# A change to a kernel

A Trainium2 kernel in raw Bass. Each change is traced through the code before it is run; then its result is given, and at the end why.

## The inputs

From the reference program:

~~~python
D_MODEL = 1024
BATCH = 1
SEQ = 256
DEPTH = 4
N_MIXERS = 3
EPS = 1e-6
D_FF = 2816
CONV_WIDTH = 3
MLA_HEADS = 16
Q_LORA = 256
KV_LORA = 128
QK_NOPE = 64
QK_ROPE = 32
QK_HEAD = QK_NOPE + QK_ROPE
V_HEAD = 64
ROPE_THETA = 10000.0
Q_BLOCK = 128
SG_WIDTH = D_MODEL
SG_GROUPS = 8
SG_CHUNK = 128
N_A = (DEPTH + 2) // 3
N_B = (DEPTH + 1) // 3
N_C = DEPTH // 3
DEPTH_2 = 2
PLE_DIM = 256
NORM_EPS = 1e-6
NEG_INF = -1e30
NUM_BUCKETS = 32
MAX_DISTANCE = 128
A_HEADS = 4
A_HEAD_DIM = 64
A_QBLOCK = 128
B_HEADS = 8
B_GROUPS = 2
B_REP = B_HEADS // B_GROUPS
B_HEAD_DIM = 64
B_CMP_LEN = 32
B_CMP_STRIDE = 16
B_CMP_HIDDEN = 256
B_SEL_BLOCK = 64
B_SEL_TOPK = 16
B_WINDOW = 512
B_QBLOCK = 64
B_SEL_FORCE = 1e6
C_HEADS = 8
C_GROUPS = 2
C_REP = C_HEADS // C_GROUPS
C_HEAD_DIM = 64
C_WINDOW = 128
C_QBLOCK = 128
A_WIDTH = A_HEADS * 2 * A_HEAD_DIM
B_WIDTH = B_HEADS * B_HEAD_DIM
B_KV = B_GROUPS * B_HEAD_DIM
C_WIDTH = C_HEADS * C_HEAD_DIM
C_KV = C_GROUPS * C_HEAD_DIM
def setup_inputs(seed=0):
    out = dict(first_inputs(seed))
    for name, value in second_inputs(seed + 1).items():
        if name != "x":
            out[name + "_2"] = value
    return out
def setup_inputs(seed=0):
    import zlib
    import numpy as np
    out = dict(_drawn_inputs(seed))
    spreads = {}
    factors = {'mla_q_norm': 6.178,
     'mla_kv_norm': 4.372,
     'mla_q_gain': 6.528,
     'mla_k_gain': 6.615,
     'sg_v_norm': 11.225,
     'diff_subln_2': 15.92,
     'nsa_cmp_pos_2': 17.116,
     'swa_sinks_2': 70.241,
     'sg_b': 3.834}
    for name, (base, spread) in spreads.items():
        noise = np.random.default_rng([zlib.crc32(name.encode()), seed]).standard_normal(out[name].shape)
        drawn = base * np.exp(spread * noise) if base else spread * noise
        out[name] = jnp.asarray(drawn.astype(out[name].dtype))
    for name, factor in factors.items():
        out[name] = (out[name] * factor).astype(out[name].dtype)
    return out
~~~

## The kernel

This version passes the check below. Parts that the changes do not touch are left out, as marked.

~~~python
from contextlib import ExitStack
import numpy as np
import concourse.bass as bass
from concourse import mybir
ALU = mybir.AluOpType
ACT = mybir.ActivationFunctionType
AX = mybir.AxisListType
F32 = mybir.dt.float32
F32R = mybir.dt.float32r
I32 = mybir.dt.int32
P = 128
TOK = 256
NT = TOK // P
D = 1024
KD = D // P
FF = 2816
EPS = 1e-6
TILE = 2048
RING = 3
# ... lines 20 to 26 stand in the diff
BIG = 3.0e38
DEEP = 4
NORM_FILL = 18
XS = ("ffn", "conv", "mla", "sg", "mix", "ple")
NEG = -1e30
QL, KVL, ROPE, NOPE, VH, QKH, MH = 256, 128, 32, 64, 64, 96, 16
RSQRT_MAGIC = float(0x5F3759DF)
TWO_PI = (6.28125, 0.0019340515136718750, 1.255665914356996e-06)
PI_IN = 3.1415925
C_ID = 0
C_FLIP = 128
C_CAUSAL = 256
C_LOWT = 512
C_CMPOK = 640
C_FREQ = 672
C_KEPT = 688
C_OHREV = C_KEPT
C_OHF = C_OHREV + 768
C_END = C_OHF + 512
ARENA = 15880
G_SGV = 20
G_CONV = 21
G_MISC = 27
G_ROWS = 28
W_AQ, W_AK, W_AV, W_BQ, W_BC, W_BS, W_BW, W_BG = 0, 512, 1024, 1536, 2048, 2304, 2560, 2816
W_CQ, W_CKV, W_G = 2840, 3352, 3608
NCMP = 15
LAM_INIT = [0.8 - 0.6 * float(np.exp(-0.3 * i)) for i in range(2)]
class Seen:
    def __init__(self):
        self.n, self.turn, self.rate, self.before = {}, None, {}, {}
    def next(self, sem, k=1):
        self.n[sem.name] = self.n.get(sem.name, 0) + k
        v = self.n[sem.name]
        if self.turn is not None:
            v = self.turn * self.rate[sem.name] + v
        return v
    def enter(self, turn, rate):
        self.turn, self.rate, self.before = turn, {s.name: r for s, r in rate}, dict(self.n)
    def leave(self, turns):
        for name, r in self.rate.items():
            assert self.n.get(name, 0) - self.before.get(name, 0) == r, (name, r)
            self.n[name] += (turns - 1) * r
        self.turn = None
def full_plan():
    plan = []
    for i in range(4):
        plan += [("norm", 3 * i), ("ffn", 1, i, 0), ("norm", 3 * i + 1)]
        plan += [("conv", i // 3)] if i % 3 == 0 else [("mla",)] if i == 1 else [("sg",)]
        plan += [("norm", 3 * i + 2), ("ffn", 1, i, 1)]
    for part, row in enumerate((8, 9, 11, 2)):
        at = plan.index(("norm", row)) + 1
        plan[at:at] = [("tables", part)]
    for i in range(2):
# ... lines 81 to 83 left out
def build(nc, A, out, plan=None):
    plan = plan or full_plan()
    with ExitStack() as ctx:
        def sb(name, shape, dt=F32):
            return ctx.enter_context(nc.sbuf_tensor(name, shape, dt))
        def sem(name):
            return ctx.enter_context(nc.semaphore(name))
# ... lines 91 to 164 left out
        KC = carve(9472, 2, TOK)
# ... lines 166 to 189 left out
        blocks = [carve(5376 + TILE * i, TILE) for i in range(4)]
        xs = blocks[2].rearrange("p (k n) -> p k n", k=KD)
        S_raw = blocks[3].rearrange("p (i k n) -> p i k n", i=4, k=4)
# ... lines 193 to 203 left out
        acc = [ctx.enter_context(nc.psum_tensor(f"acc{i}", [P, 512], F32)) for i in range(4)]
# ... lines 205 to 213 left out
        lo_ready = sem("lo_ready")
# ... lines 215 to 246 left out
        qk_ready = sem("qk_ready")
        headT_done = sem("headT_done")
        headT_ready = sem("headT_ready")
        scores_done = sem("scores_done")
        nmax_ready = sem("nmax_ready")
        exp_ready = sem("exp_ready")
        rsum_ready = sem("rsum_ready")
        pool_step = sem("pool_step")
        p_ready = sem("p_ready")
        turned = sem("turned")
        pt_ready = sem("pt_ready")
        o_done, oa_done = sem("o_done"), sem("oa_done")
        ohi_ready = sem("ohi_ready")
        olo_ready = sem("olo_ready")
        ws_in = sem("ws_in")
        ws_turned = sem("ws_turned")
        ws_ready = sem("ws_ready")
        v_ready = sem("v_ready")
        z_ready, z_turned = sem("z_ready"), sem("z_turned")
        u_scaled = sem("u_scaled")
        mix_done = sem("mix_done")
        tables_in = sem("tables_in")
        arena_free = sem("arena_free")
        tab_pe = sem("tab_pe")
        tab_dve = sem("tab_dve")
        tab_act = sem("tab_act")
        rv_stored = sem("rv_stored")
        rv_ready = sem("rv_ready")
        u_in = sem("u_in")
        kc2_in = sem("kc2_in")
        blk_ready = sem("blk_ready")
        blkhi_ready = sem("blkhi_ready")
        blklo_ready = sem("blklo_ready")
        hid_turned = sem("hid_turned")
        cmp_done = sem("cmp_done")
        ya_copied = sem("ya_copied")
        ya_ready = sem("ya_ready")
        dense_act, dense_dve = sem("dense_act"), sem("dense_dve")
        rb_done = sem("rb_done")
        ya_turned, ya_hi_ready = sem("ya_turned"), sem("ya_hi_ready")
        merged_ready, merged_turned = sem("merged_ready"), sem("merged_turned")
        ya_squares = sem("ya_squares")
        ya_scale = sem("ya_scale")
        ple_gated, ple_step = sem("ple_gated"), sem("ple_step")
        mhi_ready = sem("mhi_ready")
        mlo_ready = sem("mlo_ready")
        ple_arrived = sem("ple_arrived")
        fin_in = sem("fin_in")
        w2_in = sem("w2_in")
        fin_ready = sem("fin_ready")
        scratch = nc.dram_tensor("bias_rows", (20, 512), F32, kind="Internal").ap()
        tables_ready = sem("tables_ready")
        vn_ready = sem("vn_ready")
        stored = sem("stored")
        block_in = [sem(f"block_in{i}") for i in range(4)]
        scale_done, scale_ready = sem("scale_done"), sem("scale_ready")
        xs_step, S_summed, S_hi_ready, S_lo_ready = sem("xs_step"), sem("S_summed"), sem("S_hi_ready"), sem("S_lo_ready")
        sum_ready = sem("sum_ready")
        p1_ready, c11_gated, fast_step = sem("p1_ready"), sem("c11_gated"), sem("fast_step")
        def kpn(w):
            return w.rearrange("(k p) n -> p k n", p=P)
        def tview(buf, nk, n):
            return buf[:, 0:nk * n].rearrange("p (k n) -> p k n", k=nk)
        def ffn_weights(s):
            _, blk, i, j = s
            if blk == 1:
                return A["ffn_gate"][i, j], A["ffn_up"][i, j], A["ffn_down"][i, j]
            wi = A["ffn1_wi_2" if j == 0 else "ffn2_wi_2"][i]
            wo = A["ffn1_wo_2" if j == 0 else "ffn2_wo_2"][i]
            return wi[:, 0:FF], wi[:, FF:2 * FF], wo
        def up_tile(w, col):
            return (KD, CW, [(slice(None), kpn(w)[:, :, col:col + CW])])
        def query_tile(w, col, j):
            return (KD, CW, [(slice(P * r + 64 * g, P * r + 64 * g + 64),
                              kpn(w)[:, :, col + 256 * g + 64 * (2 * j + r):col + 256 * g + 64 * (2 * j + r) + 64])
                             for r in range(2) for g in range(2)])
        def cols_tile(w, nk, col, n):
            return (nk, n, [(slice(None), kpn(w)[:, :, col:col + n])])
        def paired_tile(w, col, n):
            return (4, n, [((slice(64 * g, 64 * g + 64), slice(None)),
                            w[256 * g:256 * g + 256, col:col + n].rearrange("(k p) n -> p k n", p=64)) for g in range(2)])
        def down_tile(w, row):
            return (2, D, [(slice(None), kpn(w[row:row + 2 * P, :]))])
        fast_stages = [s for i, s in enumerate(plan) if s[0] == "ffn" and plan[i - 1] not in (("tables", 0), ("tables", 1))]
        def blocks_of(s, c):
            wg, wu, _ = ffn_weights(s)
            return [kpn(w[512 * h:512 * h + 512, :])[:, :, FW * c:FW * c + FW] for h in range(2) for w in (wg, wu)]
        def tiles_of(s):
            if s[0] == "ffn":
                wg, wu, wd = ffn_weights(s)
                def wide(w, c):
                    return [cols_tile(w[512 * h:512 * h + 512, :], 4, FW * c, FW) for h in range(2)]
                def tail(h):
                    rows = slice(512 * h, 512 * h + 512)
                    return (4, FW, [(slice(CW * i, CW * i + CW), kpn(w[rows, :])[:, :, FW * NFC:FF])
                                    for i, w in enumerate((wg, wu))])
                if s in fast_stages:
                    downs = [down_tile(wd, FW * (j // 2) + CW * (j % 2)) for j in range(2 * NFC + 1)]
                    def chunk(spacers):
                        b11, b21, t1, b22, t2, t3, t4 = [(4, FW, None, name) for name in BLOCK_OF]
                        return [b11, spacers[0], b21, t1, spacers[1], b22, t2, spacers[2], t3, spacers[3], t4]
                    t = wide(wg, 0) + wide(wu, 0) + wide(wg, 1) + wide(wu, 1) + chunk(downs[0:4])
                    t += wide(wg, 3) + wide(wu, 3) + chunk(downs[4:7] + [tail(0)])
                    return t + [tail(1)] + downs[7:11]
                t = wide(wg, 0)
                for c in range(NFC):
                    t += wide(wu, c) + (wide(wg, c + 1) if c + 1 < NFC else [tail(0), tail(1)])
                    if c:
                        t += [down_tile(wd, FW * (c - 1) + CW * i) for i in range(2)]
                return t + [down_tile(wd, FW * (NFC - 1) + CW * i) for i in range(3)]
            if s[0] == "conv":
                w, wo = A["conv_w_in"][s[1]], A["conv_w_out"][s[1]]
                cg, h = [[[cols_tile(w[512 * k:512 * k + 512, :], 4, D * m + FW * c, FW) for k in range(2)] for c in range(2)]
                         for m in (1, 2)]
# ... lines 361 to 401 left out
        UNITS = [(0, c, h, c == 1) for h in range(4) for c in range(2)]
# ... lines 403 to 420 left out
        KIND, BANKS, TILE_AT, EVICTED, BEFORE = {}, {}, {}, {}, {}
# ... lines 422 to 443 left out
        for j, piece in enumerate(parts_in("g0", "g1", "g2")):
            PIECES.setdefault(5 + j // 2, []).append(piece)
        PIECES[YA_STEP] = parts_in("ck", "ya1", "ya0")
        for j, piece in enumerate(parts_in("b0", "b1", "g3", "g4", "g5", "b2")):
            PIECES.setdefault(YA_STEP + 1 + j // 2, []).append(piece)
        PIECES[STEPS - 2], PIECES[STEPS - 1] = ([piece] for piece in parts_in("b3"))
        PIECES[STEPS] = parts_in("b4", "b5")
        assert ("ya0", 0) in PIECES[YA_STEP]
        assert sorted(PIECES) == list(range(STEPS)) + [STEPS]
        BLOCKS_AFTER = {("q1", 1): 0, ("kk", 1): 1}
        SPLIT_LATER = ("ck", "ya1")
        first = []
        count = 0
        for s in plan:
            first.append(count)
            count += len(tiles_of(s))
        n_tiles = count
        every = [t for s in plan for t in tiles_of(s)]
        used_cols = [t[0] * t[1] for t in every]
        loaded = [n for n, t in enumerate(every) if t[2] is not None]
        slot_of = {n: r % RING for r, n in enumerate(loaded)}
        def source(n):
            return raw[slot_of[n]] if n in slot_of else blocks[BLOCK_OF[every[n][3]]]
        def after(i):
            return next((s for s in plan[i + 1:] if s[0] not in ("norm", "tables")), ("end",))
        block = ctx.enter_context(nc.Block())
        @block.sync
        def _(sp):
            seen = Seen()
            sp.dma_start(x[:], A["x"][0].rearrange("(t p) d -> p t d", p=P)).then_inc(x_in, 16)
            sp.wait_ge(rows_clear, seen.next(rows_clear))
            sp.dma_start(g_rows[0:12, :], A["norm_g"].rearrange("i j d -> (i j) d")).then_inc(gain_in, 16)
            sp.dma_start(g_rows[12:20, :], A["norm_g_2"].rearrange("i j d -> (i j) d")).then_inc(gain_in, 16)
            sp.dma_start(g_rows[G_SGV:G_SGV + 1, :], A["sg_v_norm"]).then_inc(gain_in, 16)
            sp.dma_start(g_rows[G_CONV:G_CONV + 6, :], A["conv_k"].rearrange("i j d -> (i j) d")).then_inc(gain_in, 16)
            sp.dma_start(g_rows[G_MISC:G_MISC + 1, 0:QL], A["mla_q_norm"]).then_inc(gain_in, 16)
            sp.dma_start(g_rows[G_MISC:G_MISC + 1, QL:QL + KVL], A["mla_kv_norm"]).then_inc(gain_in, 16)
            sp.dma_start(g_rows[G_MISC:G_MISC + 1, QL + KVL:QL + KVL + 256],
                          A["diff_subln_2"].rearrange("(o i) d -> o (i d)", o=1)).then_inc(gain_in, 16)
            def slot_free(r):
                if r >= RING:
                    sp.wait_ge(lo_ready, loaded[r - RING] + 1)
            def load(r):
                slot_free(r)
                n = loaded[r]
                nk, ncol, parts = every[n]
                dst = tview(raw[slot_of[n]], nk, ncol)
                for cols, src in parts:
                    rows, cols = cols if isinstance(cols, tuple) else (slice(None), cols)
                    sp.dma_start(dst[rows, :, cols], src).then_inc(landed[slot_of[n]], 16)
            def load_block(s, c, i):
                sp.dma_start(tview(blocks[i], 4, FW), blocks_of(s, c)[i]).then_inc(block_in[i], 16)
            def blocks_before(s, n0, j):
# ... lines 497 to 503 stand in the diff
                elif j == 15:
                    sp.wait_ge(S_lo_ready, seen.next(S_lo_ready))
                    load_block(s, 2, 3)
# ... lines 507 to 513 stand in the diff
                    load_block(s, 4, 3)
            r = 0
            for s, n0 in zip(plan, first):
                for j in range(len(tiles_of(s))):
                    if s in fast_stages:
                        blocks_before(s, n0, j)
                    if n0 + j in slot_of:
                        load(r)
                        r += 1
            if plan[-1][0] == "final":
                for t in range(NT):
                    sp.wait_ge(fin_ready, seen.next(fin_ready))
                    sp.dma_start(out[0, t * P:(t + 1) * P, :], xn[:, t, :]).then_inc(stored, 16)
                sp.wait_ge(stored, 16 * NT)
            else:
                sp.wait_ge(x_ready, QUARTERS * (1 + sum(s[0] not in ("norm", "tables", "final") for s in plan)))
                sp.dma_start(out[0].rearrange("(t p) d -> p t d", p=P), x[:]).then_inc(stored, 16)
                sp.wait_ge(stored, 16)
        @block.scalar
        def _(act):
            seen = Seen()
            act.dma_start(consts[:], A["consts"][:, 0:C_KEPT]).then_inc(const_in, 16)
            def split_hi(n):
                if n >= n_tiles:
                    return
# ... lines 539 to 545 stand in the diff
                c = used_cols[n]
                nc.scalar.activation(w_hi[n % RING][:, 0:c], source(n)[:, 0:c], ACT.Copy).then_inc(hi_ready, 1)
            def consumed(n):
                act.wait_ge(tile_used, seen.next(tile_used))
                split_hi(n + RING)
            def parts_hi(nk, row, dst=xT_hi, same=None, src=acc):
                for k in range(nk):
                    if k % 2 == 0:
                        act.wait_ge(xT_ready, seen.next(xT_ready))
                    g = gains[:, k, row:row + 1] if same is None else same
                    last = nc.scalar.activation(dst[:, k, :], src[k // 2][:, (k % 2) * TOK:(k % 2 + 1) * TOK],
                                                ACT.Copy, scale=g)
                    if k % 2 or k == nk - 1:
                        last.then_inc(xhi_ready, 1)
            owed = []
            def settle():
                if owed:
                    act.wait_ge(acc_done, seen.next(acc_done, QUARTERS))
                    split_hi(owed.pop() + RING)
            late = []
            def arrive():
                if late:
                    consumed(late.pop(0))
            def mean_squares():
                for t in range(NT):
                    for h in range(2):
                        cols = slice(512 * h, 512 * h + 512)
                        act.wait_ge(x_ready, seen.next(x_ready))
                        nc.scalar.activation(xn[:, t, cols], x[:, t, cols], ACT.Square, scale=float(D) ** -0.5,
                                             accum_out=ss[:, 2 * t + h:2 * t + h + 1]).then_inc(ss_ready, 1)
                    arrive()
                    arrive()
            def norm(row):
                mean_squares()
                settle()
                parts_hi(KD, row)
            starting = [True]
            gated, held = [], []
            def norm_xs(row, tiles_first):
                def square(t):
                    act.wait_ge(x_ready, seen.next(x_ready, 2))
                    nc.scalar.activation(xn[:, t, :], x[:, t, :], ACT.Square, scale=float(D) ** -0.5,
                                         accum_out=ss[:, t:t + 1]).then_inc(ss_ready, 1)
                behind = bool(gated)
                for t in range(NT):
                    if t == 1 and behind:
                        gated.pop()()
                    if t == 1 or not behind:
                        square(t)
                    if t == 0:
                        if tiles_first:
                            arrive()
                        if starting[0]:
                            split_hi(0)
# ... lines 600 to 623 left out
            def ffn(s, n0):
# ... lines 625 to 634 left out
                def hidden_hi(c, banks):
                    for b in range(banks):
                        act.wait_ge(ff_turned, seen.next(ff_turned))
                        src = acc[b] if c == 0 else up[2 + b]
                        nc.scalar.activation(ff_hi[:, c % 2, 2 * b:2 * b + 2, :],
                                             src[:].rearrange("p (k n) -> p k n", k=2), ACT.Copy).then_inc(ff_hi_ready, 1)
                def take(k):
                    nonlocal n
                    for _ in range(k):
# ... lines 644 to 658 left out
            def ffn_fast(s, n0):
# ... lines 660 to 670 left out
                def hidden_hi(c, banks):
                    for b in range(banks):
                        act.wait_ge(ff_turned, seen.next(ff_turned))
                        src = acc[b] if c == 0 else up[2 + b]
                        nc.scalar.activation(ff_hi[:, c % 2, 2 * b:2 * b + 2, :],
                                             src[:].rearrange("p (k n) -> p k n", k=2), ACT.Copy).then_inc(ff_hi_ready, 1)
# ... lines 677 to 880 left out
            def mix(s, n0):
# ... lines 882 to 885 left out
                def dense(name, part):
                    done = tile_end(name, part)
                    if done is not None:
                        act.wait_ge(tile_used, seen.next(tile_used))
                        used.append(n0 + done)
# ... lines 891 to 917 left out
                for j in range(STEPS):
# ... lines 919 to 924 left out
                    for u in (2 * j, 2 * j + 1):
                        if u < NU:
                            br, kind, h, _ = UNITS[u]
# ... lines 928 to 931 left out
                    if 0 <= j - 3 and UNITS[2 * j - 5][3]:
                        br, _, h, _ = UNITS[2 * j - 5]
# ... lines 934 to 951 left out
                def merged_hi(c):
                    for b in range(2):
                        act.wait_ge(merged_turned, seen.next(merged_turned))
                        src = up[2 * (1 - c) + b][:].rearrange("p (k n) -> p k n", k=2)
                        nc.scalar.activation(ff_hi[:, c, 2 * b:2 * b + 2, :], src, ACT.Copy).then_inc(mhi_ready, 1)
# ... lines 957 to 965 left out
            def ple(s, n0, then):
                def sigmoid(t, bank, dst):
                    return nc.scalar.activation(dst[:], up[bank][:], ACT.Sigmoid, scale=rstd[:, t:t + 1])
# ... lines 969 to 1024 left out
        def _(dve):
# ... lines 1026 to 1029 left out
            def split_lo(n):
# ... lines 1031 to 1034 left out
                nc.vector.tensor_tensor(w_lo[n % RING][:, 0:c], source(n)[:, 0:c], w_hi[n % RING][:, 0:c].bitcast(F32),
                                        ALU.subtract).then_inc(lo_ready, 1)
# ... lines 1037 to 1054 left out
            def parts_lo(nk, row, dst=xT_lo, hi=xT_hi, same=None, src=acc):
                for k in range(nk):
# ... lines 1057 to 1059 left out
                    last = nc.vector.scalar_tensor_tensor(
                        dst[:, k, :], src[k // 2][:, (k % 2) * TOK:(k % 2 + 1) * TOK], g,
# ... lines 1062 to 1153 left out
            def ffn(s, n0):
# ... lines 1155 to 1163 left out
                def hidden_lo(c, banks):
                    for b in range(banks):
                        dve.wait_ge(ff_hi_ready, seen.next(ff_hi_ready))
                        src = acc[b] if c == 0 else up[2 + b]
                        nc.vector.tensor_tensor(ff_lo[:, c % 2, 2 * b:2 * b + 2, :],
                                                src[:].rearrange("p (k n) -> p k n", k=2),
                                                ff_hi[:, c % 2, 2 * b:2 * b + 2, :].bitcast(F32),
                                                ALU.subtract).then_inc(ff_lo_ready, 1)
                def take(k):
                    nonlocal n
                    for _ in range(k):
# ... lines 1175 to 1190 left out
            def ffn_fast(s, n0):
# ... lines 1192 to 1201 left out
                def hidden_lo(c, banks):
                    for b in range(banks):
                        dve.wait_ge(ff_hi_ready, seen.next(ff_hi_ready))
                        src = acc[b] if c == 0 else up[2 + b]
                        nc.vector.tensor_tensor(ff_lo[:, c % 2, 2 * b:2 * b + 2, :],
                                                src[:].rearrange("p (k n) -> p k n", k=2),
                                                ff_hi[:, c % 2, 2 * b:2 * b + 2, :].bitcast(F32),
                                                ALU.subtract).then_inc(ff_lo_ready, 1)
                def fast(n, c):
# ... lines 1211 to 1213 left out
                    def done(name):
# ... lines 1215 to 1227 left out
                    done("u")
# ... lines 1229 to 1232 left out
                    done("v")
# ... lines 1234 to 1237 left out
                    done("w")
# ... lines 1239 to 1384 left out
            def rope(dst, src, w):
# ... lines 1386 to 1394 left out
                a1, a2 = src[..., 0:16], src[..., 16:32]
# ... lines 1396 to 1399 left out
                nc.vector.tensor_tensor(dst[..., 0:16], tmp[0], tmp[1], ALU.subtract)
                step(nc.vector.tensor_tensor(dst[..., 16:32], tmp[2], tmp[3], ALU.add))
# ... lines 1402 to 1585 left out
            def mix(s, n0):
                broadcast_rstd()
                def scaled(dst, name, m=2):
                    src = up[BANKS[name][0]][:, 0:m * TOK]
                    r = rb[:]
                    if m == 2:
                        src = src.rearrange("p (m n) -> p m n", m=2)
                        r = rb[:].rearrange("p (o n) -> p o n", o=1).broadcast_to([P, 2, TOK])
                    nc.vector.tensor_tensor(dst, src, r, ALU.mult).then_inc(dense_dve, 1)
# ... lines 1595 to 1605 left out
                for name, dst in (("aq0", AQ[:, 0:2, :]), ("aq1", AQ[:, 2:4, :]), ("ak0", AK[:, 0:2, :]),
                                  ("ak1", AK[:, 2:4, :])):
                    dve.wait_ge(tile_used, seen.next(tile_used))
                    scaled(dst, name)
                    split_lo(n0 + TILE_AT[name] + RING)
                def blocks(v):
# ... lines 1612 to 1623 left out
                def dense(name, part):
                    done = tile_end(name, part)
                    if done is not None:
                        dve.wait_ge(tile_used, seen.next(tile_used))
                        used.append(n0 + done)
# ... lines 1629 to 1663 left out
                def merge(j):
# ... lines 1665 to 1667 left out
                    for t in range(NT):
                        dst = merged[:, t, cols] if br == 0 else gates_of[j][:, t, :]
                        last = nc.vector.scalar_tensor_tensor(dst, gates_of[j][:, t, :], 1.0, up[BANKS[f"b{j}"][t]][:],
# ... lines 1671 to 1681 left out
                for j in range(STEPS):
                    for u in (2 * j, 2 * j + 1):
                        if u < NU:
                            br, kind, h, _ = UNITS[u]
# ... lines 1686 to 1695 left out
                    if 0 <= j - 3 and UNITS[2 * j - 5][3]:
                        br, _, h, _ = UNITS[2 * j - 5]
# ... lines 1698 to 1712 left out
                    for piece in PIECES.get(j, ()):
                        dense(*piece)
                        if piece in BLOCKS_AFTER:
                            blocks(BLOCKS_AFTER[piece])
                dve.wait_ge(turned, seen.next(turned, DEEP))
                def merged_lo(c):
                    for b in range(2):
                        dve.wait_ge(mhi_ready, seen.next(mhi_ready))
                        src = up[2 * (1 - c) + b][:].rearrange("p (k n) -> p k n", k=2)
                        nc.vector.tensor_tensor(ff_lo[:, c, 2 * b:2 * b + 2, :], src,
# ... lines 1723 to 1818 left out
        def _(pe):
# ... lines 1820 to 1837 left out
            def up_matmuls(n, b):
                wh, wl = tview(w_hi[n % RING], KD, CW), tview(w_lo[n % RING], KD, CW)
# ... lines 1840 to 1847 left out
            def down_matmuls(n, lh, ll, start, stop):
                wh, wl = tview(w_hi[n % RING], 2, D), tview(w_lo[n % RING], 2, D)
# ... lines 1850 to 1859 left out
            def down_half(n, lh, ll, t, stop):
                wh, wl = tview(w_hi[n % RING], 2, D), tview(w_lo[n % RING], 2, D)
# ... lines 1862 to 1869 left out
            def turn(src, nk, ready):
                for t in range(NT):
                    pe.wait_ge(ready, seen.next(ready))
                    for k in range(nk):
                        last = pe.transpose(acc[k // 2][:, (k % 2) * TOK + t * P:(k % 2) * TOK + (t + 1) * P],
                                            src[:, t, k * P:(k + 1) * P], ident)
                        if t == NT - 1 and (k % 2 or k == nk - 1):
                            last.then_inc(xT_ready, 1)
            def keep_clock(n):
                drain_banks()
                for _ in range(n):
# ... lines 1881 to 1902 left out
            def token_half(n, nk, width, k0, t, ps, start, stop):
                wh, wl = tview(w_hi[n % RING], nk, width), tview(w_lo[n % RING], nk, width)
# ... lines 1905 to 1909 left out
            def first_pair(n, width, ps):
                pe.wait_ge(lo_ready, seen.next(lo_ready))
# ... lines 1912 to 1914 left out
                pe.wait_ge(lo_ready, seen.next(lo_ready))
# ... lines 1916 to 1920 left out
            def pair(n, ps):
                for h in range(2):
                    pe.wait_ge(lo_ready, seen.next(lo_ready))
# ... lines 1924 to 1926 left out
            def token_matmuls(n, nk, ncol, col, width, k0, ps, start, stop):
                wh, wl = tview(w_hi[n % RING], nk, ncol), tview(w_lo[n % RING], nk, ncol)
# ... lines 1929 to 1936 left out
            def ups(n, wait=True):
                pe.wait_ge(lo_ready, seen.next(lo_ready))
                up_matmuls(n, take_bank())
            def down(n, c, start, stop):
                pe.wait_ge(lo_ready, seen.next(lo_ready))
                pe.wait_ge(hlo_ready, seen.next(hlo_ready))
                down_matmuls(n, hT_hi[:, c % 2], hT_lo[:, c % 2], start, stop)
            def conv(s, n0):
                def gate_tile(n, ps):
                    pe.wait_ge(lo_ready, seen.next(lo_ready))
                    wh, wl = tview(w_hi[n % RING], KD, CW), tview(w_lo[n % RING], KD, CW)
# ... lines 1948 to 1981 left out
                for q in range(2):
                    pe.wait_ge(lo_ready, seen.next(lo_ready))
                    down_matmuls(n0 + 11 + q, conv_hi[q], conv_lo[q], q == 0, False)
                gate_tile(n0 + 13, up[1])
                for q in (2, 3):
                    pe.wait_ge(lo_ready, seen.next(lo_ready))
# ... lines 1988 to 2006 left out
            def mla(s, n0):
# ... lines 2008 to 2010 left out
                pe.wait_ge(lo_ready, seen.next(lo_ready))
# ... lines 2012 to 2014 left out
                pe.wait_ge(lo_ready, seen.next(lo_ready))
# ... lines 2016 to 2025 left out
                def latent_matmuls(n, nk, ncol, col, width, k0, t, dst):
                    wh, wl = tview(w_hi[n % RING], nk, ncol), tview(w_lo[n % RING], nk, ncol)
                    tok = slice(t * P, (t + 1) * P)
                    for k in range(nk):
                        last = matmul3(dst[:, 0:width], xT_hi[:, k0 + k, tok], xT_lo[:, k0 + k, tok],
                                       wh[:, k, col:col + width], wl[:, k, col:col + width], k == 0, k == nk - 1)
                    return last
                for t in range(NT):
                    turn_latent(t)
                    if t == 0:
                        pe.wait_ge(lo_ready, seen.next(lo_ready))
# ... lines 2037 to 2042 left out
                for g in range(4):
                    if g % 2 == 0:
                        pe.wait_ge(lo_ready, seen.next(lo_ready))
# ... lines 2046 to 2082 left out
                for j in range(2):
                    pe.wait_ge(lo_ready, seen.next(lo_ready))
                    down_matmuls(*downs[j], j == 0, False)
                for j in (2, 3):
                    pe.wait_ge(lo_ready, seen.next(lo_ready))
# ... lines 2088 to 2093 left out
            def sg(s, n0):
# ... lines 2095 to 2103 left out
                first_pair(n0, FW, [up[take_bank()][:] for _ in range(NT)])
# ... lines 2105 to 2112 left out
                pair(n0 + 2, [up[take_bank()][:] for _ in range(NT)])
# ... lines 2114 to 2120 left out
                pe.wait_ge(lo_ready, seen.next(lo_ready))
# ... lines 2122 to 2126 left out
                pe.wait_ge(lo_ready, seen.next(lo_ready))
                pe.wait_ge(hlo_ready, seen.next(hlo_ready))
                down_matmuls(n0 + 9, sg_hi[1], sg_lo[1], False, False)
                for c in (2, 3):
                    pe.wait_ge(lo_ready, seen.next(lo_ready))
# ... lines 2132 to 2138 left out
            def ffn(s, n0, then, held):
                n = n0
                def turn_hidden(c, blocks):
                    pe.wait_ge(ff_prodded, seen.next(ff_prodded))
                    for m in range(blocks):
                        dst = acc[m // 2] if c == 0 else up[2 + m // 2]
                        for t in range(NT):
                            at = (m % 2) * TOK + t * P
                            last = pe.transpose(dst[:, at:at + P], ff_prod[:, t, m * P:(m + 1) * P], ident)
# ... lines 2148 to 2157 left out
                for c in range(NFC):
# ... lines 2159 to 2165 left out
                    if c:
                        if c == 1:
                            pe.wait_ge(ff_lo_ready, seen.next(ff_lo_ready, 2))
                        for i in range(2):
                            pe.wait_ge(lo_ready, seen.next(lo_ready))
# ... lines 2171 to 2177 left out
                for j, (c, i) in enumerate(last_tiles):
                    pe.wait_ge(lo_ready, seen.next(lo_ready))
# ... lines 2180 to 2191 left out
            def ffn_fast(s, n0, then):
                def turn_hidden(c, blocks):
                    pe.wait_ge(ff_prodded, seen.next(ff_prodded))
                    for m in range(blocks):
                        dst = acc[m // 2] if c == 0 else up[2 + m // 2]
                        for t in range(NT):
                            at = (m % 2) * TOK + t * P
                            last = pe.transpose(dst[:, at:at + P], ff_prod[:, t, m * P:(m + 1) * P], ident)
# ... lines 2200 to 2203 left out
                def down(n, c, i):
                    pe.wait_ge(lo_ready, seen.next(lo_ready))
                    down_matmuls(n, *hidden_of(c, i), c == 0 and i == 0, False)
                def half_pair(n, h, ps):
                    pe.wait_ge(lo_ready, seen.next(lo_ready))
# ... lines 2209 to 2211 left out
                def block_product(n, lh, ll, ps, start):
                    pe.wait_ge(lo_ready, seen.next(lo_ready))
                    wh, wl = tview(w_hi[n % RING], 4, FW), tview(w_lo[n % RING], 4, FW)
# ... lines 2215 to 2277 left out
                for j, (c, i) in enumerate(last_tiles):
                    pe.wait_ge(lo_ready, seen.next(lo_ready))
# ... lines 2280 to 2300 left out
            def mix(s, n0):
# ... lines 2302 to 2307 left out
                def dense(name, part):
# ... lines 2309 to 2312 left out
                    if part == 0 and kind or kind == "hid" or (kind == "pair" and part == 2):
                        pe.wait_ge(lo_ready, seen.next(lo_ready))
                    if kind in ("ws", "k"):
                        cols = CW if kind == "ws" else P
                        wh, wl = tview(w_hi[n % RING], KD, cols), tview(w_lo[n % RING], KD, cols)
# ... lines 2318 to 2325 left out
                    elif kind == "hid":
# ... lines 2327 to 2329 left out
                        wh, wl = tview(w_hi[(n + part) % RING], KD, CW), tview(w_lo[(n + part) % RING], KD, CW)
# ... lines 2331 to 2334 left out
                    elif kind == "b":
# ... lines 2336 to 2342 left out
                        wh, wl = tview(w_hi[n % RING], 4, FW), tview(w_lo[n % RING], 4, FW)
# ... lines 2344 to 2458 left out
                for j in range(STEPS):
                    if 0 <= j - 3:
                        br, kind, h, _ = UNITS[2 * j - 6]
# ... lines 2462 to 2493 left out
                for j in range(2):
                    pe.wait_ge(lo_ready, seen.next(lo_ready))
# ... lines 2496 to 2499 left out
                pe.wait_ge(lo_ready, seen.next(lo_ready))
                pe.wait_ge(mlo_ready, seen.next(mlo_ready))
                down_half(*downs[2], 0, False)
                pe.wait_ge(lo_ready, seen.next(lo_ready))
# ... lines 2504 to 2516 left out
            def ple(s, n0, then):
                def projection(c):
                    n = n0 + 2 + c
                    pe.wait_ge(lo_ready, seen.next(lo_ready))
                    wh, wl = tview(w_hi[n % RING], 2, 512), tview(w_lo[n % RING], 2, 512)
# ... lines 2522 to 2539 left out
                for h in range(2):
                    pe.wait_ge(lo_ready, seen.next(lo_ready))
# ... lines 2542 to 2588 left out
        def _(pool):
# ... lines 2590 to 2616 left out
            def tables():
# ... lines 2618 to 2642 left out
                for t, blocks in ((0, 7), (1, NCMP)):
                    at = 96 + P * t
                    for b in range(blocks):
# ... lines 2646 to 2651 left out
            def mix(s):
                pool.wait_ge(dense_dve, DVE_IN * s[1] + EVICTED["bc"][1])
                for v in range(2):
                    for g in range(2):
                        src = KC[64 * g:64 * g + 64, v, :]
                        pool.dma_start(KC2[0:64, v, g, :], src).then_inc(kc2_in, 16)
                        pool.dma_start(KC2[64:128, v, g, 0:TOK - 1], src[:, 1:TOK]).then_inc(kc2_in, 16)
                for i, (br, kind, h, _) in enumerate(UNITS):
# ... lines 2660 to 2664 left out
                        probabilities(i)
                    else:
                        col = 3 * h + ("cmp", "sel", "win").index(kind)
                        factors = [gB[:, t, col:col + 1] for t in range(NT)]
                        if kind == "cmp":
                            probabilities_cmp(i, factors)
                        else:
                            probabilities(i, factors)
                    if i == 15:
                        pool.wait_ge(ya_scale, seen.next(ya_scale))
                        ya = YA.rearrange("p t (h e) -> p (t h) e", h=4)
                        pool.tensor_tensor(ya, ya, rsh[:, 0:8].rearrange("p (a o) -> p a o", o=1)
                                           .broadcast_to([P, 8, P]), ALU.mult).then_inc(ya_ready, 1)
            def keys():
                def done(ins):
                    ins.then_inc(pool_step, 1)
                    pool.wait_ge(pool_step, seen.next(pool_step))
                pool.wait_ge(misc_in, 48)
                pool.wait_ge(trig_done, seen.next(trig_done))
                pool.wait_ge(kpe_ready, seen.next(kpe_ready))
                for t in range(NT):
                    last = pool.tensor_tensor(kpe[:, t, :], latent[:, t, QL + KVL:], g96[:, 1, NOPE:], ALU.mult)
                done(last)
                tmp = [kpe_tmp[:, i] for i in range(4)]
                pool.tensor_tensor(tmp[0], kpe[:, :, 0:16], cos[:], ALU.mult)
                pool.tensor_tensor(tmp[1], kpe[:, :, 16:32], sin[:], ALU.mult)
                pool.tensor_tensor(tmp[2], kpe[:, :, 16:32], cos[:], ALU.mult)
                done(pool.tensor_tensor(tmp[3], kpe[:, :, 0:16], sin[:], ALU.mult))
                pool.tensor_tensor(kpe[:, :, 0:16], tmp[0], tmp[1], ALU.subtract)
                done(pool.tensor_tensor(kpe[:, :, 16:32], tmp[2], tmp[3], ALU.add))
                pool.wait_ge(krs_ready, seen.next(krs_ready))
                def over(t, n):
                    r = rsh[:, 32 + MH * t:48 + MH * t]
                    return r.rearrange("p (h o) -> p h o", o=1).broadcast_to([P, MH, n])
                for t in range(NT):
                    pool.tensor_tensor(KF[:, t, :, 0:NOPE], KV[:, t, :, 0:NOPE], over(t, NOPE), ALU.mult)
                    last = pool.tensor_tensor(KF[:, t, :, NOPE:],
                                              kpe[:, t, :].rearrange("p (o d) -> p o d", o=1).broadcast_to([P, MH, ROPE]),
                                              over(t, ROPE), ALU.mult)
                last.then_inc(kf_ready, 1)
            def fast_operands():
                pool.wait_ge(scale_ready, seen.next(scale_ready))
                pool.tensor_tensor(xs, xT_hi[:].bitcast(F32), xT_lo[:].bitcast(F32), ALU.add).then_inc(xs_step, 1)
                pool.wait_ge(xs_step, seen.next(xs_step))
                pool.tensor_tensor(xs, xs, rb[:].rearrange("p (o n) -> p o n", o=1).broadcast_to([P, KD, TOK]),
                                   ALU.mult).then_inc(xs_step, 1)
                pool.wait_ge(xs_step, seen.next(xs_step))
                a11, a12 = xs[:, 0:4, 0:P], xs[:, 4:8, 0:P]
                a21, a22 = xs[:, 0:4, P:TOK], xs[:, 4:8, P:TOK]
                pool.tensor_tensor(S_raw[:, 0], a21, a22, ALU.subtract).then_inc(S_summed, 1)
                pool.tensor_tensor(S_raw[:, 2], a21, a11, ALU.subtract).then_inc(S_summed, 1)
                pool.wait_ge(S_summed, seen.next(S_summed, 2))
                pool.tensor_tensor(S_raw[:, 1], a11, S_raw[:, 0], ALU.subtract).then_inc(S_summed, 1)
# ... lines 2718 to 2745 stand in the diff
                    for h in range(MH):
                        probabilities(h)
                elif s[0] == "sg":
                    sg()
                elif s[0] == "tables":
                    if s[1] == 0:
                        tables()
                elif s[0] == "mix":
                    mix(s)
                elif s[0] == "ple":
                    pool.wait_ge(x_ready, QUARTERS * residuals)
                    pool.wait_ge(fast_step, len(STEPS_OF) * (fast_chunks - 1) + STEPS_OF["w"])
                    pool.dma_start(ple_in, A["p_2"][s[1], 0].rearrange("(t p) d -> p t d", p=P)
                                   ).then_inc(ple_arrived, 16)
                residuals += s[0] not in ("norm", "tables", "final")
            if plan[-1][0] == "final":
                pool.wait_ge(x_ready, QUARTERS * (residuals - 1))
                pool.dma_start(gfin, A["final_norm_2"].partition_broadcast(P)).then_inc(fin_in, 16)
_INS = ["x", "positions", "norm_g", "ffn_gate", "ffn_up", "ffn_down", "conv_w_in", "conv_k", "conv_w_out", "mla_w_a",
        "mla_q_norm", "mla_w_uq", "mla_kv_norm", "mla_w_ukv", "mla_q_gain", "mla_k_gain", "mla_w_o", "sg_w_in",
        "sg_v_norm", "sg_w_s", "sg_b", "sg_w_out", "p_2", "norm_g_2", "ffn1_wi_2", "ffn1_wo_2", "w_in_2",
        "diff_lambda_2", "diff_subln_2", "nsa_cmp_pos_2", "nsa_cmp_w1_2", "nsa_cmp_w2_2", "swa_sinks_2",
        "w_branch_2", "w_out_2", "ffn2_wi_2", "ffn2_wo_2", "w_ple_2", "w_ple_gate_2", "rel_bias_2", "final_norm_2"]
def shape_constants():
    c = np.zeros((P, C_END), np.float32)
    q = np.arange(P)[:, None]
    c[:, C_ID:C_ID + P] = np.eye(P)
    c[:, C_FLIP:C_FLIP + P] = np.eye(P)[::-1]
    c[:, C_CAUSAL:C_CAUSAL + 2 * P] = np.where(P + q - np.arange(2 * P)[None] >= 0, 0.0, NEG)
    c[:, C_LOWT:C_LOWT + P] = (q <= np.arange(P)[None])
    for t in range(2):
        c[:, C_CMPOK + 15 * t:C_CMPOK + 15 * t + 15] = (P * t + q - 16 * np.arange(15)[None] - 31 >= 0)
    f = np.arange(0, ROPE, 2, dtype=np.float32) / np.float32(ROPE)
    c[:, C_FREQ:C_FREQ + 16] = np.float32(1.0) / np.float32(10000.0) ** f
    def one_hot(dist, masked):
        n = np.maximum(dist, 0)
        nf = np.maximum(n, 1).astype(np.float32)
        large = 16 + (np.log(nf / np.float32(16)) / np.float32(np.log(8.0)) * np.float32(16)).astype(np.int32)
        b = np.where(n < 16, n, np.minimum(large, 31))
        o = np.zeros((33, dist.size), np.float32)
        o[np.where(masked, 32, b), np.arange(dist.size)] = 1.0
        return o
    d = 255 - np.arange(384)
    c[0:33, C_OHREV:C_OHREV + 384] = one_hot(d, d < 0)
    c[0:33, C_OHREV + 384:C_OHREV + 768] = one_hot(d, (d < 0) | (d >= 128))
    d = np.arange(512) - 256
    c[0:33, C_OHF:C_OHF + 512] = one_hot(d, d < 0)
    return c
def kernel(**inputs):
    import concourse.bacc as bacc
    from concourse.bass_utils import run_bass_kernel_spmd
    nc = bacc.Bacc("TRN2", target_bir_lowering=False, num_devices=1)
    arrays, A = {}, {}
# ... lines 2799 to 2806 left out
~~~

## The check

Each version is built for the chip and then run in the instruction-level simulator with its race detector on. The run must end, and the outputs must be finite and agree with the reference within bounds. A version can fail by a data race, a semaphore race, a deadlock, NaN or inf, wrong values, a read of memory that it has not written, or a refusal by the build. The simulator fills memory that was never written with NaN and refuses most reads of bytes that still belong to an earlier tile. The race detector takes semaphore waits and drains, with what follows from them, as order. Queue order serves between TensorE's matmuls and transposes, except in the row-tile case below; on another engine it does not order a compute instruction's write after an earlier compute instruction's read, whatever the distance. It also counts as data races, when nothing orders them, two engines on one PSUM bank and 32-partition quadrant, reads included; two matmuls from different row tiles of one tiling mode into one bank and quadrant; and two Pool instructions in which different Q7 cores both read or both write the same 16 partitions, the cores being counted from each operand's start partition. A wait on an engine's compute instruction covers its earlier compute instructions. Most reads of SBUF or PSUM bytes last written under another tensor's name are refused, padding included.

## Change 1, to the kernel above

~~~diff
--- before.py
+++ after.py
@@ -20,7 +20,7 @@
 CW = 256
 FW = 512
 NFC = FF // FW
-BLOCK_OF = {"B11": 0, "B21": 2, "T1": 0, "B22": 3, "T2": 0, "T3": 1, "T4": 2}
+BLOCK_OF = {"B11": 0, "B21": 2, "T1": 0, "B22": 3, "T2": 0, "T3": 3, "T4": 0}
 STEPS_OF = {"v": 1, "u": 2, "c12": 3, "c22": 4, "w": 5, "c21": 6}
 QUARTERS = 4
 HSCALE = 0.125
@@ -497,7 +497,6 @@
                 if j == 9:
                     sp.wait_ge(scale_ready, seen.next(scale_ready))
                     load_block(s, 2, 0)
-                    load_block(s, 2, 1)
                 elif j == 12:
                     sp.wait_ge(S_summed, seen.next(S_summed, 4))
                     load_block(s, 2, 2)
@@ -507,7 +506,6 @@
                 elif j == 22:
                     sp.wait_ge(lo_ready, n0 + 18 + 1)
                     load_block(s, 4, 0)
-                    load_block(s, 4, 1)
                 elif j == 24:
                     load_block(s, 4, 2)
                 elif j == 27:
@@ -539,7 +537,7 @@
                 if n in slot_of:
                     act.wait_ge(landed[slot_of[n]], seen.next(landed[slot_of[n]], 16 * len(every[n][2])))
                 elif every[n][3][0] == "T":
-                    act.wait_ge(sum_ready, seen.next(sum_ready))
+                    act.wait_ge(sum_ready, seen.next(sum_ready, 16))
                 else:
                     b = block_in[BLOCK_OF[every[n][3]]]
                     act.wait_ge(b, seen.next(b, 16))
@@ -2718,28 +2716,17 @@
                 pool.wait_ge(S_summed, seen.next(S_summed))
                 pool.tensor_tensor(S_raw[:, 3], a12, S_raw[:, 1], ALU.subtract).then_inc(S_summed, 1)
                 seen.next(S_summed)
-            def fast_sums(n):
-                a, b, c, d = blocks
-                pool.wait_ge(block_in[1], seen.next(block_in[1], 16))
-                pool.wait_ge(lo_ready, n + 1)
-                pool.tensor_tensor(a, a, b, ALU.add).then_inc(sum_ready, 1)
-                seen.next(sum_ready)
-                pool.wait_ge(block_in[3], seen.next(block_in[3], 16))
-                pool.wait_ge(lo_ready, n + 3 + 1)
-                pool.tensor_tensor(a, a, d, ALU.add).then_inc(sum_ready, 1)
-                done = seen.next(sum_ready)
-                pool.tensor_tensor(b, b, d, ALU.add).then_inc(sum_ready, 1)
-                seen.next(sum_ready)
-                pool.wait_ge(sum_ready, done)
-                pool.wait_ge(lo_ready, n + 2 + 1)
-                pool.tensor_tensor(c, c, a, ALU.add).then_inc(sum_ready, 1)
-                seen.next(sum_ready)
+            def fast_sums(s, n, c):
+                _, b12, b21, b22 = blocks_of(s, c)
+                for dst, src, split in ((0, b12, n), (0, b22, n + 3), (3, b12, n + 5), (0, b21, n + 6)):
+                    pool.wait_ge(lo_ready, split + 1)
+                    pool.dma_start(tview(blocks[dst], 4, FW), src, accum_op=ALU.add).then_inc(sum_ready, 16)
             residuals, fast_chunks = 0, 0
             for s, n0 in zip(plan, first):
                 if s in fast_stages:
                     fast_operands()
-                    fast_sums(n0 + 8)
-                    fast_sums(n0 + 23)
+                    fast_sums(s, n0 + 8, 2)
+                    fast_sums(s, n0 + 23, 4)
                     fast_chunks += 2
                 if s[0] == "mla":
                     keys()
~~~

### Trace

**1. The diff, hunk by hunk.**
- `BLOCK_OF`: `"T3"` moves from block 1 to block 3, and `"T4"` from block 2 to block 0.
- `blocks_before`, j == 9 and j == 22: `load_block(s, 2, 1)` and `load_block(s, 4, 1)` go, so `block_in[1]` is never raised.
- `split_hi`: the `"T"` branch now counts `sum_ready` by 16 instead of 1.
- `fast_sums`: four Pool `tensor_tensor` adds become four Pool-issued accumulating DMAs from DRAM into blocks 0, 0, 3, 0, each adding 16 to `sum_ready`. The waits on `block_in[1]`, `block_in[3]` and `sum_ready` go.
- Call sites: `fast_sums(s, n0 + 8, 2)` and `fast_sums(s, n0 + 23, 4)`.

**2. Are the sums still the same numbers?** `blocks_of` iterates h outside and (wg, wu) inside, so its entries are B11, B12, B21, B22. `_, b12, b21, b22` names them correctly.
- Before: T1 = B11+B12, T2 = T1+B22, T3 = B12+B22, T4 = B21+T2.
- After: block 0 goes B11, then +B12 (T1), +B22 (T2), +B21 (T4). Block 3 goes B22, then +B12 (T3).

The sums agree up to the order of fp32 additions. `BLOCK_OF` reads T1, T2 and T4 from block 0 and T3 from block 3, which matches.

**3. Tile numbers inside a chunk.** The list is `[b11, spacers[0], b21, t1, spacers[1], b22, t2, spacers[2], t3, spacers[3], t4]`. With n = n0+8:

| tile | number |
|---|---|
| B11 | n |
| B21 | n+2 |
| T1 | n+3 |
| B22 | n+5 |
| T2 | n+6 |
| T3 | n+8 |
| T4 | n+10 |

The second chunk starts at 8+11+4 = 23, which matches `n0 + 23`.

**4. Does each accumulate wait for the last reader of the old bytes?** `split_lo` reads `source(n)` and raises `lo_ready`; its subtraction also reads `w_hi`, so ACT's split comes before it.
- T1 overwrites B11 and waits for n+1: B11 is split.
- T2 overwrites T1 and waits for n+4: T1 is split.
- T3 overwrites B22 and waits for n+6: B22 is split.
- T4 overwrites T2 and waits for n+7: T2 is split.

These are the right tile numbers. For T1 and T3 the load of the destination block is covered by ACT's own wait, `b = block_in[BLOCK_OF[...]]`, made before splitting B11 or B22, and that split lies behind `lo_ready`. So the loads have landed before the accumulate reads its destination.

**5. Is the DMA legal?** Source and destination are fp32, [128, 4, 512]. It is issued from `pool`, and the Trainium skill's DMA page ties accumulate during DMA to that software path. One partition holds 4·512 = 2048 elements in runs of 2 KiB, each destination element is named once, and the partitions are dim 0. No cast is involved.

**6. Are the block reloads safe with the new placement?** Block 0 is reloaded at j == 22 after `sp.wait_ge(lo_ready, n0 + 18 + 1)`. T4 is tile n0+8+10 = n0+18, now the last reader of block 0, so that constant covers it. Block 3's last reader is T3, tile n0+16, and its reload at j == 27 follows the same wait on the same queue. Block 2 now ends at B21, tile n0+10, and reloads at j == 24. Block 1 has no reader left in the fast chunks: no name in `BLOCK_OF` maps to it and `fast_sums` no longer touches it.

**7. Can the waits deadlock?** T1's issue needs only B11's split; ACT's T1 split needs only T1's DMA. T3's issue needs B22's split, which precedes T2's split. T4's issue needs T2's split, which needs T2's DMA, already issued ahead of it on Pool. The order T1, T2, T3, T4 therefore advances. SP's loads depend on `lo_ready`, not on Pool's DMAs directly. No cycle appears.

**8. Can one `sum_ready` wait be met by a different DMA?** ACT's successive targets are 16, 32, 48, 64, then 80 to 128 in the second chunk. Each value assumes that DMAs finish in issue order.
- Target 16 (T1): T2 cannot be issued until T1 is split (`lo_ready` ≥ n+4), so only T1 can supply it.
- Target 32 (T2, before splitting n+6): T2 is issued at `lo_ready` ≥ n+4. The next DMA, T3, needs only `lo_ready` ≥ n+6, the split of B22. That split needs `block_in[3]` and its place in the split order; it does not need T2's data. Pool does not wait for T2 before starting T3.

So T2 and T3 may both be in flight, raising the same semaphore, while ACT waits for 32.

**9. Does issue order on Pool close that?** The two DMAs follow each other on Pool's queue, but the skill's DMA page says that two DMAs through one engine are not ordered. It warns about this shape: with two DMAs in flight on one semaphore, the later one's early engine completions can fill the count. T1's 16 plus 8 from T2 and 8 from T3 gives 32 with block 0 only partly accumulated. If T3 finishes first, 16+16 meets it with T2 outstanding. The old Pool adds did not have separate DMA completions, and the old fourth add also carried `pool.wait_ge(sum_ready, done)`.

**10. Does another chain force T2 before T3?** T3's only gate is `pool.wait_ge(lo_ready, split + 1)` with split = n+5. The path behind it is DVE's `lo_ready` at n+5, then ACT's hi split at n+5, then `block_in[3]`. ACT's wait for T2 stands at tile n+6, one later. Nothing in this chain contains T2's completion.

**11. The remaining targets.** Target 48 (T3) has the same gap: T4 is issued at `lo_ready` ≥ n+7, T2's split, which does not imply that T3 is complete. So T3 and T4 may overlap on `sum_ready` as well. Target 64 needs all four. The next chunk's T1 waits for `lo_ready` ≥ n0+24, after T4's split at n0+18, so chunks do not mix.

**12. Weighing.** Arithmetic, block lifetimes, legality and progress hold. The fault is the shared `sum_ready`: targets 32 and 48 can be met by increments of different unordered DMAs, in every fast stage. A data race of ACT's read of block 0 against T2's write would follow from that wait, so the semaphore race is expected first. What could still let it pass is a detector that treats one Pool queue's DMA completions as ordered.

Verdict before the run: it fails with a semaphore race (chance of passing: 20 in 100).

### Result

The version failed with a semaphore race.

~~~text
SemaphoreRace: Pool (I-26666) increments semaphore 216:sum_ready from 32 to 48 and is not ordered after Activation (I-1249)'s wait for it >= 32, which can be met by Pool (I-26664) (incremented it to 32) and also by this update: on hardware the wait may pass after either.
~~~

## Trying a fix

Step 8 found it: I-26664 is T2's accumulate, I-26666 T3's, I-1249 ACT's wait for 32; step 11 gives the same gap at 48. While they share `sum_ready` and ACT waits for each count, each accumulate must be issued only after its predecessor's full count; a wait in Pool's loop orders every target.

~~~diff
--- before.py
+++ after.py
@@ -2722,4 +2722,5 @@
                     pool.wait_ge(lo_ready, split + 1)
                     pool.dma_start(tview(blocks[dst], 4, FW), src, accum_op=ALU.add).then_inc(sum_ready, 16)
+                    pool.wait_ge(sum_ready, seen.next(sum_ready, 16))
             residuals, fast_chunks = 0, 0
             for s, n0 in zip(plan, first):
~~~

T3's increments now follow Pool's wait for 32, hence the increments that ACT's wait counted; 48 and 64 follow likewise, across chunks too. Pool counts 16 per DMA, as ACT does, and each wait needs only a DMA already issued, so no deadlock cycle appears. The remaining risk is a hidden fault where left-out stages reuse the blocks with their changed last readers, though ACT and DVE splits should order those. Passing is likely. Chance of passing: 86 in 100.

The patched version passed the check.

The run confirms that the added wait cures the fault; the patched version was not run on a chip. On one shared semaphore the counts need that order, though T2 and T3, and T3 and T4, no longer overlap in flight. Each of these pairs writes different blocks, so separate semaphores should allow the overlap. `lo_ready` at n+4 already put T2 behind T1, and n0+24 the next chunk behind T4, so the waits after T1 and after T4 are redundant. The run did not test each wait alone.

## Why change 1 failed

A partial count on a shared semaphore names a DMA only if no later DMA on it can start before the awaited one is known complete. The Trainium skill's DMA page gives this as observed on trn2, so a chip could read block 0 too early. Before the change the increments came from Pool `tensor_tensor` adds, where, by the check's rule, a wait on an instruction covers that engine's earlier ones.

The trace in hindsight. Steps 8 and 10 decided it: T3 needs only the split of tile n+5, while T2 is awaited at n+6.

Step 9 is false in "If T3 finishes first, 16+16 meets it with T2 outstanding". By the same page each engine's +1 lands only after that engine's earlier writes, and on this path all 16 engines post one, so T3's full 16 implies T2's. The mixed case, 16 + 8 + 8 = 32, stands. The message words it per update ("after either"), coarser than the page.

Steps 4 and 10 lean on `split_lo`'s unprinted waits. The result settles the doubt in step 12 about Pool-queue completions counting as ordered: they do not. The data race in step 12 would be a consequence; the message does not report one, and the patched version shows none.

To carry over. When engine adds on one counting semaphore become DMAs, check for each wait whether the next DMA on that semaphore can be issued before the awaited one is known complete; if it can, the count does not identify which DMA landed.
